# Start-up and tail latency: split first weight unit, early g_mix vectors in their own PSUM step, PE warm-up, respaced early adds, rebalanced final scaling

A Trainium2 kernel in raw Bass, reviewed for correctness before it was run.

## The reference

~~~python
import math
import jax
import jax.numpy as jnp
from jax import lax
import numpy as np
D_MODEL = 1024
BATCH = 1
SEQ = 256
DEPTH = 2
MEM_LEN = 256
POOL_WIDTH = D_MODEL // 2
POOL_GROUPS = 4
POOL_WINDOWS = (2, 4, 8, 16)
POOL_GROUP_IN = POOL_WIDTH // POOL_GROUPS
POOL_GROUP_OUT = D_MODEL // POOL_GROUPS
CONV_WIDTH = D_MODEL // 2
CONV_KERNEL = 31
IN_COLS = POOL_WIDTH + 2 * CONV_WIDTH + 2 * D_MODEL
N_XHEADS = 4
XHEAD_DIM = D_MODEL // N_XHEADS
D_FF = 2816
N_EXPERTS = 8
TOP_K = 2
N_DENSE = (DEPTH + 1) // 2
N_MOE = DEPTH // 2
EPS = 1e-6
kernel_name = "hybrid_pool_conformer_xattn_moe_trunk"
def rmsnorm(x, g):
    xf = x.astype(jnp.float32)
    y = xf * lax.rsqrt(jnp.mean(xf * xf, axis=-1, keepdims=True) + EPS)
    return (y * g.astype(jnp.float32)).astype(x.dtype)
def layernorm(x, g, b):
    xf = x.astype(jnp.float32)
    mu = jnp.mean(xf, axis=-1, keepdims=True)
    var = jnp.mean(jnp.square(xf - mu), axis=-1, keepdims=True)
    y = (xf - mu) * lax.rsqrt(var + EPS)
    return (y * g.astype(jnp.float32) + b.astype(jnp.float32)).astype(x.dtype)
def causal_multiscale_pool(u, w_pool, pool_scale):
    B, S, _ = u.shape
    ug = u.reshape(B, S, POOL_GROUPS, POOL_GROUP_IN).astype(jnp.float32)
    cs = jnp.cumsum(ug, axis=1)
    t = jnp.arange(1, S + 1, dtype=jnp.float32)
    outs = []
    for g, w in enumerate(POOL_WINDOWS):
        c = cs[:, :, g]
        lag = jnp.pad(c, ((0, 0), (w, 0), (0, 0)))[:, :S]
        cnt = jnp.minimum(t, float(w))[None, :, None]
        outs.append((c - lag) / cnt - ug[:, :, g])
    pooled = jnp.stack(outs, axis=2).astype(u.dtype)
    y = jnp.einsum('bsgc,gcd->bsgd', pooled, w_pool)
    return y.reshape(B, S, D_MODEL) * pool_scale
def conformer_conv(v, w_dw, b_dw, ln_g, ln_b, w_pw):
    a, b = jnp.split(v, 2, axis=-1)
    u = a * jax.nn.sigmoid(b)
    u = lax.conv_general_dilated(
        u, w_dw, window_strides=(1,), padding=[(CONV_KERNEL - 1, 0)],
        dimension_numbers=('NWC', 'WIO', 'NWC'),
        feature_group_count=CONV_WIDTH) + b_dw
    u = jax.nn.silu(layernorm(u, ln_g, ln_b))
    return u @ w_pw
def memory_cross_attention(h, m, w_q, w_kv, w_o):
    B, S, _ = h.shape
    M = m.shape[1]
    q = (h @ w_q).reshape(B, S, N_XHEADS, XHEAD_DIM)
    k, v = jnp.split(m @ w_kv, 2, axis=-1)
    k = k.reshape(B, M, N_XHEADS, XHEAD_DIM)
    v = v.reshape(B, M, N_XHEADS, XHEAD_DIM)
    s = jnp.einsum('bshd,bmhd->bhsm', q, k).astype(jnp.float32) * (XHEAD_DIM ** -0.5)
    p = jax.nn.softmax(s, axis=-1).astype(v.dtype)
    o = jnp.einsum('bhsm,bmhd->bshd', p, v).reshape(B, S, D_MODEL)
    return o @ w_o
def swiglu(h, w_gu, w_down):
    g, u = jnp.split(h @ w_gu, 2, axis=-1)
    return (jax.nn.silu(g) * u) @ w_down
def moe_swiglu(h, w_router, b_router, w_gu, w_down):
    B, S, D = h.shape
    tok = h.reshape(B * S, D)
    logits = tok.astype(jnp.float32) @ w_router.astype(jnp.float32) + b_router.astype(jnp.float32)
    top_v, top_i = lax.top_k(logits, TOP_K)
    gates = jax.nn.softmax(top_v, axis=-1)
    combine = jnp.sum(jax.nn.one_hot(top_i, N_EXPERTS, dtype=jnp.float32) * gates[..., None], axis=1)
    out = jnp.zeros((B * S, D), jnp.float32)
    for e in range(N_EXPERTS):
        out = out + combine[:, e:e + 1] * swiglu(tok, w_gu[e], w_down[e]).astype(jnp.float32)
    return out.reshape(B, S, D).astype(h.dtype)
def setup_inputs(seed: int = 0) -> dict:
    key = jax.random.key(seed)
    ks = iter(jax.random.split(key, 32))
    f32 = jnp.float32
    def w(shape, fan_in):
        return jax.random.normal(next(ks), shape, f32) * (fan_in ** -0.5)
    def gain(shape):
        return 1.0 + 0.01 * jax.random.normal(next(ks), shape, f32)
    def bias(shape):
        return 0.01 * jax.random.normal(next(ks), shape, f32)
    return {
        "x": jax.random.normal(next(ks), (BATCH, SEQ, D_MODEL), f32),
        "mem": jax.random.normal(next(ks), (BATCH, MEM_LEN, D_MODEL), f32),
        "g_mix": gain((DEPTH, D_MODEL)),
        "w_in": w((DEPTH, D_MODEL, IN_COLS), D_MODEL),
        "w_pool": w((DEPTH, POOL_GROUPS, POOL_GROUP_IN, POOL_GROUP_OUT), POOL_GROUP_IN),
        "pool_scale": 1.0 + 0.02 * jax.random.normal(next(ks), (DEPTH, D_MODEL), f32),
        "w_dw": w((DEPTH, CONV_KERNEL, 1, CONV_WIDTH), CONV_KERNEL),
        "b_dw": bias((DEPTH, CONV_WIDTH)),
        "conv_ln_g": gain((DEPTH, CONV_WIDTH)),
        "conv_ln_b": bias((DEPTH, CONV_WIDTH)),
        "w_conv_out": w((DEPTH, CONV_WIDTH, D_MODEL), CONV_WIDTH),
        "w_mix_out": w((DEPTH, D_MODEL, D_MODEL), D_MODEL),
        "g_xattn": gain((DEPTH, D_MODEL)),
        "g_mem": gain((DEPTH, D_MODEL)),
        "w_xq": w((DEPTH, D_MODEL, D_MODEL), D_MODEL),
        "w_xkv": w((DEPTH, D_MODEL, 2 * D_MODEL), D_MODEL),
        "w_xo": w((DEPTH, D_MODEL, D_MODEL), D_MODEL),
        "g_ffn": gain((DEPTH, D_MODEL)),
        "w_ffn_gu": w((N_DENSE, D_MODEL, 2 * D_FF), D_MODEL),
        "w_ffn_down": w((N_DENSE, D_FF, D_MODEL), D_FF),
        "w_router": w((N_MOE, D_MODEL, N_EXPERTS), D_MODEL),
        "b_router": bias((N_MOE, N_EXPERTS)),
        "w_moe_gu": w((N_MOE, N_EXPERTS, D_MODEL, 2 * D_FF), D_MODEL),
        "w_moe_down": w((N_MOE, N_EXPERTS, D_FF, D_MODEL), D_FF),
        "g_final": gain((D_MODEL,)),
    }
def reference(x, mem, g_mix, w_in, w_pool, pool_scale, w_dw, b_dw, conv_ln_g, conv_ln_b,
              w_conv_out, w_mix_out, g_xattn, g_mem, w_xq, w_xkv, w_xo, g_ffn,
              w_ffn_gu, w_ffn_down, w_router, b_router, w_moe_gu, w_moe_down, g_final):
    split_at = [POOL_WIDTH, POOL_WIDTH + 2 * CONV_WIDTH]
    for i in range(DEPTH):
        h = rmsnorm(x, g_mix[i])
        u_pool, v_conv, gate_logits = jnp.split(h @ w_in[i], split_at, axis=-1)
        gate_pool, gate_conv = jnp.split(jax.nn.sigmoid(gate_logits), 2, axis=-1)
        y_pool = causal_multiscale_pool(u_pool, w_pool[i], pool_scale[i])
        y_conv = conformer_conv(v_conv, w_dw[i], b_dw[i], conv_ln_g[i], conv_ln_b[i], w_conv_out[i])
        x = x + (gate_pool * y_pool + gate_conv * y_conv) @ w_mix_out[i]
        h = rmsnorm(x, g_xattn[i])
        m = rmsnorm(mem, g_mem[i])
        x = x + memory_cross_attention(h, m, w_xq[i], w_xkv[i], w_xo[i])
        h = rmsnorm(x, g_ffn[i])
        if i % 2 == 0:
            x = x + swiglu(h, w_ffn_gu[i // 2], w_ffn_down[i // 2])
        else:
            x = x + moe_swiglu(h, w_router[i // 2], b_router[i // 2], w_moe_gu[i // 2], w_moe_down[i // 2])
    return rmsnorm(x, g_final)
_drawn_inputs = setup_inputs
def setup_inputs(seed=0):
    import zlib
    import numpy as np
    out = dict(_drawn_inputs(seed))
    spreads = {}
    factors = {'g_mix': 3.067,
     'conv_ln_g': 6.317,
     'conv_ln_b': 4.026,
     'g_xattn': 8.0,
     'g_mem': 8.0,
     'g_final': 185.002,
     'g_ffn': 8.0,
     'b_router': 64.0}
    for name, (base, spread) in spreads.items():
        noise = np.random.default_rng([zlib.crc32(name.encode()), seed]).standard_normal(out[name].shape)
        drawn = base * np.exp(spread * noise) if base else spread * noise
        out[name] = jnp.asarray(drawn.astype(out[name].dtype))
    for name, factor in factors.items():
        out[name] = (out[name] * factor).astype(out[name].dtype)
    return out
~~~

## The kernel before

This version passed the check below.

Parts that the change does not touch are left out, as marked.

~~~python
import math
from contextlib import ExitStack
import concourse.bass as bass
from concourse import mybir
F32 = mybir.dt.float32
F32R = mybir.dt.float32r
I32 = mybir.dt.int32
ALU = mybir.AluOpType
ACT = mybir.ActivationFunctionType
X_AXIS = mybir.AxisListType.X
P = 128
EPS = 1e-6
UNIT = 2048
RING_A = 4
RING_M = 11
HL = 3
class BankPlan:
    def __init__(self):
        self.used = [0] * 8
        self.of = {}
        self.before = {}
        self.last = [None] * 8
    def add(self, label, bank):
        self.used[bank] += 1
        assert label not in self.of, label
        self.of[label] = (bank, self.used[bank])
# ... lines 27 to 61 left out
def trunk(nc, x, mem, g_mix, w_in, w_pool, pool_scale, w_dw, b_dw, conv_ln_g, conv_ln_b, w_conv_out,
          w_mix_out, g_xattn, g_mem, w_xq, w_xkv, w_xo, g_ffn, w_ffn_gu, w_ffn_down, w_router,
          b_router, w_moe_gu, w_moe_down, g_final, out):
    DEPTH, D = g_mix.shape
    S = x.shape[1]
    KC = D // P
    NT = S // P
    CW = w_dw.shape[3]
    CC = CW // P
    TAPS = w_dw.shape[1]
    PAD = TAPS - 1
    WINDOWS = (2, 4, 8, 16)
    PPAD = max(WINDOWS)
    NH = 4
    HD = D // NH
    FF = w_ffn_down.shape[1]
    FB = 256
    NB = FF // FB
    NE = w_moe_gu.shape[1]
    VROWS = 4 * DEPTH * KC + DEPTH * KC + 3 * DEPTH * CC
    assert (D, S, CW, DEPTH, NE) == (1024, 256, 512, 2, 8) and NB * FB == FF and VROWS <= P
    units = stream_plan(DEPTH, NB)
    NA = len(units)
    index = {u: n for n, u in enumerate(units)}
    MW = [1024, 1024, 512, 256]
    MB = len(MW)
    assert sum(MW) == FF
    F0 = [sum(MW[:b]) for b in range(MB)]
    PIECES = [(b, h) for b in range(MB) for h in range(max(1, MW[b] // 512))]
    MP = len(PIECES)
    piece = {bh: n for n, bh in enumerate(PIECES)}
    before_block = [sum(c < b for c, h in PIECES) for b in range(MB)]
    moe = expert_units(MW)
    NM = len(moe)
    assert NM % RING_M == 0 and NM % HL == 0
    plan = BankPlan()
    plan.add(("vec",), 0)
    def norm_id(kind, L):
        return {"mix": (0, 4), "mem": (1, 1), "xattn": (2, 5), "ffn": (3, 6), "final": (7, 7)}[kind][L]
    def plan_norm(kind, L, at=(4, 5, 6, 7), pieces=range(4)):
        for b in pieces:
            plan.add(("norm", norm_id(kind, L), b), at[b])
    V_BANK, COUT_BANK, MIX_BANK = (6, 0), 2, (6, 4)
    plan_norm("mix", 0)
    for (kind, L, j) in units:
        if kind in ("a", "b"):
# ... lines 108 to 163 left out
    GATHER_BANK = (0, 1, 5, 6)
# ... lines 165 to 168 left out
    G_BANK, U_BANK, HT_BANK = (0, 5), (1, 6), (2, 7)
    ROWS_BANK = (6, 1)
    SC_BANK = (0, 5, 2, 6)
# ... lines 172 to 190 left out
    with ExitStack() as ctx:
        def sb(name, shape, dt=F32):
            return ctx.enter_context(nc.sbuf_tensor(name, shape, dt))
        def sem(name):
            return ctx.enter_context(nc.semaphore(name))
        bank = [ctx.enter_context(nc.psum_tensor(f"bank{b}", [P, 512], F32)) for b in range(8)]
# ... lines 197 to 229 left out
        WH = sb("WH", [P, HL, UNIT], F32R)
        WL = sb("WL", [P, HL, UNIT], F32R)
        xs = sb("xs", [P, NT, D])
        xn = sb("xn", [P, NT, D])
        def share(*users):
            made = []
            for tensors in users:
                with ExitStack() as scope:
                    made += [scope.enter_context(nc.sbuf_tensor(n, s, d)) for n, s, d in tensors]
# ... lines 239 to 251 left out
        XH = sb("XH", [P, KC, S], F32R)
        XL = sb("XL", [P, KC, S], F32R)
# ... lines 254 to 261 left out
        PM = sb("PM", [P, NT, P])
# ... lines 263 to 266 left out
        PT = XH[:, 0:NT, P:2 * P]
# ... lines 268 to 297 left out
        xrows = nc.dram_tensor("xrows", [2 * NE * P, D], F32).ap()
# ... lines 299 to 303 left out
        GC = {"mix": 0, "xattn": DEPTH * KC, "mem": 2 * DEPTH * KC, "ffn": 3 * DEPTH * KC}
# ... lines 305 to 340 left out
        zero_ready, rq_ready, lgT_ready = sem("zero_ready"), sem("rq_ready"), sem("lgT_ready")
        zeros_set, xrows_zero, ebase_set, dispatch, xrows_out, xg_in, gate_pair = (sem(n) for n in (
            "zeros_set", "xrows_zeroed", "expert_bases", "dispatch", "rows_dispatched", "rows_loaded",
            "gate_pair"))
        y_out, y_stored, early_go, early_in, early_add = (sem(n) for n in (
            "y_evicted", "y_stored", "early_go", "early_in", "early_added"))
        nit_ready, cur_ready, PM_ready, PMr_ready, PT_ready, g_hi, g_lo, y_hi, y_lo, out_ready, stored = (
            sem(n) for n in ("nit_ready", "cur_ready", "PM_ready", "PMr_ready", "PT_ready", "gather_hi",
                             "gather_lo", "y_hi", "y_lo", "out_ready", "stored"))
        gained, out_scaled = sem("gained"), sem("out_scaled")
        ROUTE_DIFF, ROUTE_RANK, ROUTE_COUNT = 10, 13, 16
        DISPATCH_STEPS = 20
        POOL_STEPS = 2 + 5 * CC
        def full(label):
            b, k = plan.of[label]
            return bank_full[b], k
        def upto(turn, each, first):
            return turn * each + first
        def mfull(label, turn):
# ... lines 360 to 403 left out
            if label:
                b, k = per.of[label]
                return bank_full[b], upto(turn, per.used[b], off * per.used[b] + base[b] + k)
            return unit_used, upto(turn, used_per, off * used_per + used_base + moe_used[i % NM])
        XN = {("mix", 0): 0, ("mem", 0): 1, ("mix", 1): 2, ("ffn", 1): 3}
        def xadd(L, stage, i):
            return 12 * L + {"mix": 0, "xo": 4, "ffn": 8}[stage] + i + 1
        def read(label):
            kind, *r = label
            if kind == "vec":
                return vec_ready, 1
            if kind == "norm":
                N, b = r
                return (ht_hi if N == norm_id("mem", 0) else ht_lo), 4 * N + b + 1
            if kind == "logitsT":
                return lgT_ready, 1
            if kind in ("logits", "rank", "count", "gather"):
                return {"logits": (sel_ready, 4),
                        "rank": (route, ROUTE_RANK), "count": (route, ROUTE_COUNT),
                        "gather": (g_lo, r[0] + 1 if r else 0)}[kind]
            L = r[0]
# ... lines 425 to 472 left out
        def gu_src(w, j):
            v = w.rearrange("(k p) (s f) -> p k s f", p=P, s=2)
            return v[:, 4 * (j % 2):4 * (j % 2) + 4, :, (j // 2) * FB:(j // 2) * FB + FB]
        def wdst(kind, slot):
            r = raw[slot]
            if kind in ("a", "b", "pin", "gate", "k", "q"):
# ... lines 479 to 488 left out
        def rows_T(b):
            return bank[ROWS_BANK[b]][:, :].rearrange("p (c s) -> p c s", c=4)
        def width(n):
            return 1024 if n < NA and units[n][0] == "wpool" else UNIT
        block = ctx.enter_context(nc.Block())
        @block.sync
        def _(sp):
            for t in range(NT):
                sp.dma_start(xs[:, t, :], x[0].rearrange("(t p) d -> p t d", p=P)[:, t]).then_inc(x_in[t], 16)
            sp.dma_start(wdst("a", 0), wsrc(*units[0])).then_inc(raw_landed[0], 16)
            r = 0
            for src in (g_mix, g_xattn, g_mem, g_ffn, pool_scale, b_dw, conv_ln_g, conv_ln_b):
                v = src.rearrange("l (k p) -> (l k) p", p=P)
                sp.dma_start(rows[r:r + v.shape[0], 0, :], v).then_inc(rows_in, 16)
                r += v.shape[0]
            sp.dma_start(rows[0:TAPS * CC, 1:1 + DEPTH, :],
                         w_dw.rearrange("l k o (c p) -> (k o c) l p", p=P)).then_inc(rows_in, 16)
            sp.dma_start(brow[:, :], b_router).then_inc(rows_in, 16)
            for n, (kind, L, j) in list(enumerate(units))[1:]:
                if n >= RING_A:
                    sp.wait_ge(lo_ready, n - RING_A + 1)
                dst, src = wdst(kind, n % RING_A), wsrc(kind, L, j)
                if kind == "gu":
                    for s in range(2):
                        sp.dma_start(dst[:, :, s, :], src[:, :, s, :]).then_inc(raw_landed[n % RING_A], 16)
                else:
                    sp.dma_start(dst, src).then_inc(raw_landed[n % RING_A], 16)
            def load_expert_unit(e, i):
                kind, b, q = moe[i]
                s = i % RING_M
                if kind == "down":
                    w = w_moe_down[0].rearrange("e (b k p) n -> e b p k n", k=2, p=P)
                    src = w[bass.ds(e, 1), F0[b] // 256 + q].rearrange("o p k n -> (o p) k n")
                    sp.dma_start(wdst("down", s), src).then_inc(raw_landed[s], 16)
                    return
                w = w_moe_gu[0].rearrange("e (k p) (s f) -> e p k s f", p=P, s=2)
                f0, fw = F0[b], MW[b]
                if kind == "gu":
                    ks = KC * 128 // fw
                    dst = raw[s].rearrange("p (k s f) -> p k s f", s=2, f=fw)
                    for h in range(2):
                        src = w[bass.ds(e, 1), :, ks * q:ks * q + ks, h, f0:f0 + fw].rearrange("o p k f -> (o p) k f")
                        sp.dma_start(dst[:, :, h, :], src).then_inc(raw_landed[s], 16)
                else:
                    h = 0 if kind == "g" else 1
                    src = w[bass.ds(e, 1), :, 2 * q:2 * q + 2, h, f0:f0 + fw].rearrange("o p k f -> (o p) k f")
                    sp.dma_start(raw[s].rearrange("p (k f) -> p k f", k=2), src).then_inc(raw_landed[s], 16)
            last_dense = {i: max(n for n in range(NA) if n % RING_A == i) for i in range(RING_A)}
            for i in (0, 3, 1, 4, 5, 2, *range(6, RING_M)):
                if i < RING_A:
                    sp.wait_ge(lo_ready, last_dense[i] + 1)
                elif i == RING_A:
                    sp.wait_ge(s_lo, CC * DEPTH)
# ... lines 542 to 578 left out
        LANDS = {"gu": 32}
# ... lines 580 to 707 left out
        def _(act):
            a = nc.scalar
            def hi(n):
                if n >= NA:
                    i = n - NA
                    act.wait_ge(raw_landed[i % RING_M], landed_base[i % RING_M] + moe_landed[i])
                else:
                    act.wait_ge(raw_landed[n % RING_A], dense_landed[n])
                if n >= HL:
                    act.wait_ge(*through(n - HL))
                s = raw[n % RING_A] if n < NA else raw[(n - NA) % RING_M]
                a.activation(WH[:, n % HL, 0:width(n)], s[:, 0:width(n)], ACT.Copy).then_inc(hi_ready, 1)
            def squares(N, src, pieces, ready):
                for i, (m, t) in enumerate(pieces):
                    act.wait_ge(*ready(i, t))
                    ms = slice(m * 512, m * 512 + 512)
                    a.activation(xn[:, t, ms], src[:, t, ms], ACT.Square, scale=D ** -0.5,
                                 accum_out=ss[:, N, t, m:m + 1]).then_inc(sq_done, 1)
            BY_HALF = [(m, t) for m in range(2) for t in range(NT)]
            BY_TILE = [(m, t) for t in range(NT) for m in range(2)]
            def norm_hi(kind, L, pieces=range(4)):
                N = norm_id(kind, L)
                for b in pieces:
                    act.wait_ge(*full(("norm", N, b)))
                    ps = bk(("norm", N, b))[:, :].rearrange("p (c s) -> p c s", c=2)
                    for c in range(2):
# ... lines 734 to 738 left out
                        lambda i, t: (x_add, xadd(L, stage, 2 * m + i)))
            def v_copies(L, m):
                for t in range(NT):
                    act.wait_ge(*full(("v", L, m, t)))
                    a.activation(v_sb[:, t, m * 512:m * 512 + 512], bk(("v", L, m, t))[:, :],
                                 ACT.Copy).then_inc(v_ready, 1)
            def copy_hi(out, in_, full_label, s):
                act.wait_ge(*full(full_label))
                a.activation(out, in_, ACT.Copy).then_inc(s, 1)
            squares(norm_id("mix", 0), xs, BY_TILE, lambda i, t: (x_in[t], 16))
            hi(0)
            act.dma_start(mem_in, mem[0].rearrange("(t p) d -> p t d", p=P)).then_inc(mem_in_s, 16)
            act.wait_ge(vec_ready, 1)
            act.wait_ge(c_one, 1)
            norm_hi("mix", 0)
            act.dma_start(wr[:, :, :], w_router[0].rearrange("(k p) e -> p k e", p=P)).then_inc(router_in, 16)
            hi(1)
            for n, (kind, L, j) in enumerate(units):
                if n < NA - 1 and (kind, j) != ("cout", 1):
                    hi(n + 2)
                if (kind, L, j) == ("a", 0, 0):
                    squares(norm_id("mem", 0), mem_in, BY_TILE, lambda i, t: (mem_in_s, 16))
                if (kind, L, j) == ("a", 0, 1):
                    for b in range(4):
# ... lines 763 to 765 left out
                if kind == "b":
                    if L or j:
                        act.wait_ge(cu_ready, 2 * L + j)
                    act.wait_ge(*full(("b", L, j)))
                    a.activation(sg, bk(("b", L, j))[:, :].rearrange("p (c s) -> p c s", c=2),
                                 ACT.Sigmoid).then_inc(sig_b, 1)
                if kind == "pin":
                    act.wait_ge(*full(("pin", L, j)))
                    if L:
                        act.wait_ge(s_lo, CC * L)
                    a.activation(pu[:, 2 * j:2 * j + 2, PPAD:PPAD + S],
                                 bk(("pin", L, j))[:, :].rearrange("p (c s) -> p c s", c=2),
                                 ACT.Copy).then_inc(pu_ready, 1)
                if kind == "gate":
                    act.wait_ge(*full(("gate", L, j)))
                    a.activation(gates[:, 2 * j:2 * j + 2, :],
                                 bk(("gate", L, j))[:, :].rearrange("p (c s) -> p c s", c=2),
                                 ACT.Sigmoid).then_inc(gate_ready, 1)
                if (kind, L, j) in (("b", 0, 1), ("gu", 0, 5)):
                    ML = 0 if kind == "b" else 1
                    act.wait_ge(ht_hi, 4 * norm_id("mem", 0) + 4)
                    for c in range(KC):
                        a.activation(mTh[:, c, :], memT[:, c, :], ACT.Copy,
                                     scale=gcol("mem", ML, c)).then_inc(mT_hi, 1)
                if kind == "gate" and j == 5:
                    act.wait_ge(pool_step, POOL_STEPS * (L + 1))
                    a.activation(SH[:, 0:4:2, :], s1[:, 0:4:2, PPAD:PPAD + S], ACT.Copy).then_inc(pooled_hi, 1)
                    a.activation(SH[:, 1:4:2, :], s2[:, 0:3:2, PPAD:PPAD + S], ACT.Copy).then_inc(pooled_hi, 1)
                if kind == "k":
                    act.wait_ge(*full(("k", L, j)))
                    a.activation(kT[:, 2 * j:2 * j + 2, :],
                                 bk(("k", L, j))[:, :].rearrange("p (c s) -> p c s", c=2),
                                 ACT.Copy).then_inc(kT_ready, 1)
                if (kind, j) == ("v", 0):
                    act.wait_ge(cen_ready, L + 1)
                    a.activation(sqc, acc, ACT.Square).then_inc(csq_ready, 1)
                    a.activation(unused[:, 2 * L:2 * L + 1], ones[:, 0:1], ACT.Sqrt)
                if kind == "v" and j == 1:
# ... lines 804 to 807 left out
                    for c in range(CC):
                        act.wait_ge(cnorm, CC * L + c + 1)
                        a.activation(sgc[:, c, :], acc[:, c, :], ACT.Silu, bias=col(LB0, L, CC, c),
                                     scale=col(LG0, L, CC, c)).then_inc(csilu, 1)
                        if c:
                            act.wait_ge(csilu, CC * L + c)
                            a.activation(SH[:, c - 1, :], sgc[:, c - 1, :], ACT.Copy).then_inc(s_hi, 1)
                    act.wait_ge(csilu, CC * L + CC)
                    a.activation(SH[:, CC - 1, :], sgc[:, CC - 1, :], ACT.Copy).then_inc(s_hi, 1)
                if kind == "cout":
                    for b in (2 * j, 2 * j + 1):
# ... lines 819 to 821 left out
                        a.activation(XH[:, 2 * b:2 * b + 2, :], gates[:, 8 + 2 * b:10 + 2 * b, :],
                                     ACT.Copy).then_inc(z_hi, 1)
                if (kind, j) in (("mix", 2), ("q", 0)):
                    norm_hi("xattn", L, (0, 1) if kind == "mix" else (2, 3))
# ... lines 826 to 904 left out
            def turn_scalar(turn, last):
# ... lines 906 to 918 left out
                def hT_hi_m(b):
                    for h in range(max(1, MW[b] // 512)):
                        act.wait_ge(*mfull(("hT", b, h), turn))
                        w = min(MW[b], 512)
                        a.activation(hThm[:, h * 512:h * 512 + w], mbk(("hT", b, h))[:, 0:w],
                                     ACT.Copy).then_inc(hT_hi, 1)
                def rows_hi(b):
                    act.wait_ge(*mfull(("rowsT", b), turn))
                    a.activation(XH[:, 4 * b:4 * b + 4, 0:P], rows_T(b), ACT.Copy).then_inc(g_hi, 1)
                for i, (kind, b, q) in enumerate(moe):
                    hi_m(i + 2)
# ... lines 930 to 936 left out
                    if (kind, b, q) == ("down", MB - 2, 0):
                        hT_hi_m(MB - 1)
                        if last:
                            act.wait_ge(*mfull(("rowsT", 0), turn))
                            a.activation(PT, bank[ROWS_BANK[0]][:, 0:S].rearrange("p (t s) -> p t s", t=NT),
                                         ACT.Copy).then_inc(PT_ready, 1)
                        else:
                            rows_hi(0)
                    if (kind, b, q) == ("down", MB - 2, 1) and not last:
                        rows_hi(1)
                    if (kind, b) == ("down", MB - 1):
                        act.wait_ge(y_stored, upto(turn, 16, 16))
                        for m in range(2):
                            act.wait_ge(*mfull(("y", m), turn))
                            if last:
                                a.activation(yh[:, m, :], bank[3 + m][:, :], ACT.Copy).then_inc(y_hi, 1)
                            else:
                                a.activation(ysb[:, m * 512:m * 512 + 512], bank[3 + m][:, :],
                                             ACT.Copy).then_inc(y_out, 1)
            with act.Fori(0, n) as it:
                act.wait_ge(tab_ready, it + 1)
                a.activation(cnts[:, 3:4], cnts[:, 2:3], ACT.Silu).then_inc(tab_ready, 1)
                turn_scalar(it, False)
            turn_scalar(n, True)
            squares(norm_id("final", 0), xs, BY_HALF, lambda i, t: (x_add, xadd(1, "ffn", i)))
            act.wait_ge(rstd_ready, norm_id("final", 0) + 1)
            for m in range(2):
                ms = slice(m * 512, m * 512 + 512)
                act.wait_ge(gained, 2 * m + 1)
                a.activation(xn[:, 0, ms], xs[:, 0, ms], ACT.Copy, scale=rs[:, norm_id("final", 0), 0:1]
                             ).then_inc(out_scaled, 1)
                act.wait_ge(out_scaled, m + 1)
                act.dma_start(out[0].rearrange("(t p) d -> p t d", p=P)[:, 0, ms], xn[:, 0, ms]).then_inc(stored, 16)
        @block.vector
        def _(dve):
            v = nc.vector
            dve.wait_ge(c_cnt0, 1 + CC)
            v.reciprocal(icnt[:, :, :], m16[:, :, :]).then_inc(c_cnt, 1)
            def lo(n):
                dve.wait_ge(hi_ready, n + 1)
                s = raw[n % RING_A] if n < NA else raw[(n - NA) % RING_M]
                w = width(n)
                v.tensor_tensor(WL[:, n % HL, 0:w], s[:, 0:w], WH[:, n % HL, 0:w].bitcast(F32),
                                ALU.subtract).then_inc(lo_ready, 1)
            def norm_var(N):
                dve.wait_ge(sq_done, 4 * N + 4)
                v.scalar_tensor_tensor(vv[:, N, :], ss[:, N, :, 0], EPS, ss[:, N, :, 1], ALU.add,
                                       ALU.add).then_inc(var_ready, 1)
            def norm_scale(N, src):
                norm_var(N)
                dve.wait_ge(rstd_ready, N + 1)
                for t in range(NT):
                    v.tensor_scalar(xn[:, t], src[:, t], rs[:, N, t:t + 1], None, ALU.mult).then_inc(xn_ready, 1)
            def norm_lo(kind, L, pieces=range(4)):
                N = norm_id(kind, L)
# ... lines 992 to 1016 left out
                                               ALU.mult, ALU.add).then_inc(conv_step, 1)
                    conv_n[0] += 1
            def add_x(L, stage, kind, halves):
                for m in halves:
                    for t in range(NT):
                        label = (kind, L, m, t)
                        dve.wait_ge(*full(label))
                        v.tensor_tensor(xs[:, t, m * 512:m * 512 + 512], xs[:, t, m * 512:m * 512 + 512],
                                        bk(label)[:, :], ALU.add).then_inc(x_add, 1)
            norm_scale(norm_id("mix", 0), xs)
            lo(0)
            dve.wait_ge(*full(("vec",)))
            v.tensor_copy(vec[:, 0:VROWS], bank[0][:, 0:VROWS]).then_inc(c_cnt, 1)
            v.tensor_copy(bias[:, :], bank[0][:, 504:504 + NE]).then_inc(c_cnt, 1)
            v.tensor_copy(vec[:, VROWS:], bank[0][:, P:P + DEPTH * TAPS * CC]).then_inc(vec_ready, 1)
            dve.wait_ge(vec_ready, 1)
            dve.wait_ge(c_cnt, 3)
            norm_lo("mix", 0)
            lo(1)
            for n, (kind, L, j) in enumerate(units):
                if n < NA - 1 and (kind, j) not in (("cout", 1), ("q", 0)):
                    lo(n + 2)
                if (kind, L, j) == ("a", 0, 0):
                    norm_scale(norm_id("mem", 0), mem_in)
                    dve.sem_inc(ht_lo, 4)
                if kind == "b":
                    dve.wait_ge(sig_b, 2 * L + j + 1)
                    dve.wait_ge(*full(("a", L, j)))
                    dve.wait_ge(c_pad, 2)
                    v.tensor_tensor(cu[:, 2 * j:2 * j + 2, PAD:PAD + S],
                                    bk(("a", L, j))[:, :].rearrange("p (c s) -> p c s", c=2), sg,
                                    ALU.mult).then_inc(cu_ready, 1)
                    conv_taps(L, 5)
                if (kind, j) == ("a", 1):
                    conv_taps(L, 7)
                if kind == "pin":
                    conv_taps(L, 4 if (L, j) == (0, 0) else 8)
                if kind == "gate":
                    conv_taps(L, 8)
                if (kind, L, j) in (("pin", 0, 0), ("gu", 0, 5)):
                    ML = 0 if kind == "pin" else 1
                    for c in range(KC):
                        dve.wait_ge(mT_hi, 8 * ML + c + 1)
                        v.scalar_tensor_tensor(mTl[:, c, :], memT[:, c, :], gcol("mem", ML, c),
                                               mTh[:, c, :].bitcast(F32), ALU.mult,
                                               ALU.subtract).then_inc(mT_lo, 1)
                if kind == "gate" and j == 5:
                    dve.wait_ge(pooled_hi, 2 * L + 1)
                    v.tensor_tensor(SL[:, 0:4:2, :], s1[:, 0:4:2, PPAD:PPAD + S],
                                    SH[:, 0:4:2, :].bitcast(F32), ALU.subtract).then_inc(pooled_lo, 1)
                    dve.wait_ge(pooled_hi, 2 * L + 2)
                    v.tensor_tensor(SL[:, 1:4:2, :], s2[:, 0:3:2, PPAD:PPAD + S],
                                    SH[:, 1:4:2, :].bitcast(F32), ALU.subtract).then_inc(pooled_lo, 1)
                if kind == "wpool":
                    for b in range(4):
                        dve.wait_ge(*full(("wpool", L, b)))
                        for c in range(2):
                            k = 2 * b + c
# ... lines 1075 to 1079 left out
                if (kind, j) == ("v", 0):
                    dve.wait_ge(*full(("mean", L)))
                    v.scalar_tensor_tensor(acc, bank[4][:, 0:S].unsqueeze(1).to_broadcast([P, CC, S]),
                                           -1.0 / CW, acc, ALU.mult, ALU.add).then_inc(cen_ready, 1)
                if (kind, j) == ("v", 1):
                    dve.wait_ge(*full(("var", L)))
                    v.tensor_scalar(sqc[:, 1, :], bank[5][:, 0:S], 1.0 / CW, EPS, ALU.mult, ALU.add).then_inc(cvar, 1)
                    dve.wait_ge(cstd, L + 1)
# ... lines 1088 to 1116 left out
                if (kind, j) == ("q", 1):
                    N = norm_id("xattn", L)
# ... lines 1119 to 1162 left out
                if (kind, L, j) == ("xo", 1, 3):
                    N = norm_id("ffn", 1)
# ... lines 1165 to 1264 left out
            def turn_vector(turn, last):
# ... lines 1266 to 1282 left out
                def gated(b, h, label, up):
# ... lines 1284 to 1286 left out
                    v.tensor_tensor(hhm[:, hs], sgm[:, hs], up, ALU.mult).then_inc(h_ready, 1)
                def add_early(p):
                    j, m = divmod(p, 2)
                    t = j % NT
# ... lines 1291 to 1297 left out
                for i, (kind, b, q) in enumerate(moe):
# ... lines 1299 to 1313 left out
                    if (kind, b, q) == ("down", MB - 2, 1) and not last:
                        rows_lo(1)
                    if last and (kind, b, q) == ("u", 0, 0):
                        v.tensor_copy(cur[:, 0, :], slotT[:, :, bass.ds(n, 1)].rearrange("p t o -> p (t o)")
                                      ).then_inc(cur_ready, 1)
                        dve.wait_ge(cur_ready, 1)
                        for t in range(NT):
                            ins = v.tensor_scalar(PM[:, t, :], iota[:, :], cur[:, 0, t:t + 1], None, ALU.is_equal)
                        ins.then_inc(PM_ready, 1)
                    if last and 16 <= i < 24:
                        add_early(i - 16)
                    if last and (kind, b) == ("down", MB - 1):
                        for m in range(2):
                            dve.wait_ge(y_hi, m + 1)
                            v.tensor_tensor(yl[:, m, :], bank[3 + m][:, :], yh[:, m, :].bitcast(F32),
                                            ALU.subtract).then_inc(y_lo, 1)
            with dve.Fori(0, n) as it:
                turn_vector(it, False)
            turn_vector(n, True)
            dve.wait_ge(early_add, 4 * NT)
# ... lines 1334 to 1336 left out
                dve.wait_ge(*scattered(r, n))
                xv = xs[:, t, m * 512:m * 512 + 512]
                v.scalar_tensor_tensor(xv, bank[SC_BANK[r]][:, :], cur[:, 1, t:t + 1], xv,
                                       ALU.mult, ALU.add).then_inc(x_add, 1)
            N = norm_id("final", 0)
            dve.wait_ge(gfin_in, 16)
            for r in range(4):
                m, t = divmod(r, 2)
                dve.wait_ge(sq_done, 4 * N + r + 1)
                if r == 3:
                    norm_var(N)
                xv = xs[:, t, m * 512:m * 512 + 512].rearrange("p (c s) -> p c s", c=4)
                v.tensor_tensor(xv, xv, fin_gain[:, 4 * m:4 * m + 4, :], ALU.mult).then_inc(gained, 1)
            dve.wait_ge(rstd_ready, N + 1)
            dve.wait_ge(gained, 4)
            for m in range(2):
                ms = slice(m * 512, m * 512 + 512)
                v.tensor_scalar(xn[:, 1, ms], xs[:, 1, ms], rs[:, N, 1:2], None, ALU.mult).then_inc(out_ready, 1)
        @block.tensor
        def _(pe):
            te = nc.tensor
            def claim(label):
                if plan.before[label]:
                    pe.wait_ge(*read(plan.before[label]))
                return bank[plan.of[label][0]]
            def done(ins, label):
                ins.then_inc(bank_full[plan.of[label][0]], 1)
            def mm3(out, ah, al, bh, bl, start, stop):
                te.matmul(out, ah, bh, start=start, stop=False)
                te.matmul(out, ah, bl, start=False, stop=False)
                return te.matmul(out, al, bh, start=False, stop=stop)
            def split(n):
                pe.wait_ge(lo_ready, n + 1)
                return WH[:, n % HL, :], WL[:, n % HL, :]
            def to_feature_major(kind, L, src, ready, pieces=range(4)):
                for b in pieces:
                    label = ("norm", norm_id(kind, L), b)
# ... lines 1374 to 1380 left out
                    done(ins, label)
            def norm_T(kind, L):
                to_feature_major(kind, L, xn, lambda t: (xn_ready, 2 * XN[kind, L] + t + 1))
            def x_T(kind, L, stage, m):
# ... lines 1385 to 1388 left out
                    for b in pieces:
                        for c in range(2):
                            k = 2 * b + c
                            ins = te.transpose(ps[b][:, c * S + t * P:c * S + t * P + P],
                                               xs[:, t, k * P:k * P + P], ident[:, :])
                        if t == NT - 1:
                            done(ins, ("norm", N, b))
            pe.wait_ge(c_id, 2)
            pe.wait_ge(c_one, 1)
            norm_T("mix", 0)
            pe.wait_ge(rows_in, 16 * (8 + 1 + 1))
            ps = claim(("vec",))
            te.transpose(ps[:, 0:VROWS], rows[0:VROWS, 0, :], ident[0:VROWS, 0:VROWS])
            R = TAPS * CC
            for L in range(DEPTH):
                te.transpose(ps[:, P + L * R:P + L * R + R], rows[0:R, 1 + L, :], ident[0:R, 0:R])
            done(te.matmul(ps[:, 504:504 + NE], ones[0:1, :], brow[0:1, :], start=True, stop=True), ("vec",))
            def feature_major(n, label, right_h, right_l, k_chunks, cols, ready=None):
                wh, wl = split(n)
                wh = wh.rearrange("p (k n) -> p k n", k=k_chunks)
                wl = wl.rearrange("p (k n) -> p k n", k=k_chunks)
                for ct in range(cols // P):
                    if ct % 2 == 0:
                        lab = label(ct // 2)
                        ps = claim(lab)
                    o = ps[:, (ct % 2) * S:(ct % 2) * S + S]
                    cs = slice(ct * P, ct * P + P)
                    for k in range(k_chunks):
                        if ready and ct == 0:
                            pe.wait_ge(*ready(k))
                        ins = mm3(o, wh[:, k, cs], wl[:, k, cs], right_h[:, k, :], right_l[:, k, :],
                                  k == 0, k == k_chunks - 1)
                    if ct % 2 == 1:
                        done(ins, lab)
            def q_part(L, j, c, chunks):
                wh, wl = split(index["q", L, j])
                wh = wh.rearrange("p (k n) -> p k n", k=KC)
                wl = wl.rearrange("p (k n) -> p k n", k=KC)
                ps = claim(("q", L, j)) if (c, chunks[0]) == (0, 0) else bk(("q", L, j))
                for k in chunks:
# ... lines 1429 to 1432 left out
                if (c, chunks[-1]) == (1, KC - 1):
                    done(ins, ("q", L, j))
            def token_major(n, kind, L, j, left_h, left_l, ready=None):
                wh, wl = split(n)
                wh = wh.rearrange("p (k n) -> p k n", k=4)
# ... lines 1438 to 1448 left out
                                  kk == 0, kk == KC - 1)
                    if kh == 1:
                        done(ins, label)
                if kh == 0:
                    ins.then_inc(unit_used, 1)
            for n, (kind, L, j) in enumerate(units):
                if kind in ("a", "b", "pin", "gate"):
                    feature_major(n, lambda i: (kind, L, j), XH, XL, KC, 256, (kind, j) == ("a", 0) and
                                  (lambda k: (ht_lo, 4 * norm_id("mix", L) + k // 2 + 1)))
                    if (kind, L, j) == ("b", 0, 0):
                        norm_T("mem", 0)
                elif kind == "wpool":
                    pe.wait_ge(pooled_lo, 2 * L + 2)
                    wh, wl = split(n)
                    for b in range(4):
                        ps = claim((kind, L, b))
                        for c in range(2):
                            cs = slice(b * 256 + c * P, b * 256 + c * P + P)
                            ins = mm3(ps[:, c * S:c * S + S], wh[:, cs], wl[:, cs], SH[:, b, :], SL[:, b, :],
# ... lines 1468 to 1480 left out
                elif kind == "v":
                    token_major(n, kind, L, j, mTh, mTl)
                    if j == 0:
                        pe.wait_ge(conv_step, (L + 1) * TAPS * CC)
                        ps = claim(("mean", L))
                        for c in range(CC):
# ... lines 1487 to 1594 left out
            N = norm_id("ffn", 1)
# ... lines 1596 to 1751 left out
_INS = ["x", "mem", "g_mix", "w_in", "w_pool", "pool_scale", "w_dw", "b_dw", "conv_ln_g", "conv_ln_b",
        "w_conv_out", "w_mix_out", "g_xattn", "g_mem", "w_xq", "w_xkv", "w_xo", "g_ffn", "w_ffn_gu",
        "w_ffn_down", "w_router", "b_router", "w_moe_gu", "w_moe_down", "g_final"]
def kernel(**inputs):
# ... lines 1756 to 1760 left out
    for name in _INS:
        a = np.ascontiguousarray(inputs[name])
        arrays[f"in_{name}"] = a
        args.append(nc.dram_tensor(f"in_{name}", a.shape, mybir.dt.from_np(a.dtype), kind="ExternalInput").ap())
    out = nc.dram_tensor("out", inputs["x"].shape, F32, kind="ExternalOutput").ap()
# ... lines 1766 to 1769 left out
~~~

## The change

The change shortens the head and tail of the trunk. At the start only the g_mix rows are transposed before the first norm, and the other vectors follow after the first matmul unit. The first weight unit arrives, splits and is consumed in two halves, ScalarE and VectorE each scale one token tile, and dummy matmuls warm the PE. At the end the early expert adds are spread over quieter units, the variance is computed one step sooner, and VectorE takes one more quarter of the output scaling.

~~~diff
--- before.py
+++ after.py
@@ -13,8 +13,10 @@
 UNIT = 2048
 RING_A = 4
 RING_M = 11
 HL = 3
+EARLY_AT = (13, 14, 17, 18, 21, 22, 25, 26)
+WARM_UP = 8
 class BankPlan:
     def __init__(self):
         self.used = [0] * 8
         self.of = {}
@@ -94,9 +96,10 @@
     moe = expert_units(MW)
     NM = len(moe)
     assert NM % RING_M == 0 and NM % HL == 0
     plan = BankPlan()
-    plan.add(("vec",), 0)
+    plan.add(("vec",), 3)
+    plan.add(("vec2",), 3)
     def norm_id(kind, L):
         return {"mix": (0, 4), "mem": (1, 1), "xattn": (2, 5), "ffn": (3, 6), "final": (7, 7)}[kind][L]
     def plan_norm(kind, L, at=(4, 5, 6, 7), pieces=range(4)):
         for b in pieces:
@@ -346,8 +349,10 @@
             "y_evicted", "y_stored", "early_go", "early_in", "early_added"))
         nit_ready, cur_ready, PM_ready, PMr_ready, PT_ready, g_hi, g_lo, y_hi, y_lo, out_ready, stored = (
             sem(n) for n in ("nit_ready", "cur_ready", "PM_ready", "PMr_ready", "PT_ready", "gather_hi",
                              "gather_lo", "y_hi", "y_lo", "out_ready", "stored"))
+        first_half, hi_half, lo_half, gmix_in, x1_scaled = (sem(n) for n in (
+            "first_half", "hi_half", "lo_half", "gmix_in", "x1_scaled"))
         gained, out_scaled = sem("gained"), sem("out_scaled")
         ROUTE_DIFF, ROUTE_RANK, ROUTE_COUNT = 10, 13, 16
         DISPATCH_STEPS = 20
         POOL_STEPS = 2 + 5 * CC
@@ -409,10 +414,10 @@
         def xadd(L, stage, i):
             return 12 * L + {"mix": 0, "xo": 4, "ffn": 8}[stage] + i + 1
         def read(label):
             kind, *r = label
-            if kind == "vec":
-                return vec_ready, 1
+            if kind in ("vec", "vec2"):
+                return vec_ready, 1 if kind == "vec" else 4
             if kind == "norm":
                 N, b = r
                 return (ht_hi if N == norm_id("mem", 0) else ht_lo), 4 * N + b + 1
             if kind == "logitsT":
@@ -494,11 +499,13 @@
         @block.sync
         def _(sp):
             for t in range(NT):
                 sp.dma_start(xs[:, t, :], x[0].rearrange("(t p) d -> p t d", p=P)[:, t]).then_inc(x_in[t], 16)
-            sp.dma_start(wdst("a", 0), wsrc(*units[0])).then_inc(raw_landed[0], 16)
-            r = 0
-            for src in (g_mix, g_xattn, g_mem, g_ffn, pool_scale, b_dw, conv_ln_g, conv_ln_b):
+            sp.dma_start(rows[0:DEPTH * KC, 0, :], g_mix.rearrange("l (k p) -> (l k) p", p=P)).then_inc(gmix_in, 16)
+            sp.dma_start(wdst("a", 0)[:, 0:4], wsrc(*units[0])[:, 0:4]).then_inc(first_half, 16)
+            sp.dma_start(wdst("a", 0)[:, 4:8], wsrc(*units[0])[:, 4:8]).then_inc(raw_landed[0], 16)
+            r = DEPTH * KC
+            for src in (g_xattn, g_mem, g_ffn, pool_scale, b_dw, conv_ln_g, conv_ln_b):
                 v = src.rearrange("l (k p) -> (l k) p", p=P)
                 sp.dma_start(rows[r:r + v.shape[0], 0, :], v).then_inc(rows_in, 16)
                 r += v.shape[0]
             sp.dma_start(rows[0:TAPS * CC, 1:1 + DEPTH, :],
@@ -744,14 +751,23 @@
                                  ACT.Copy).then_inc(v_ready, 1)
             def copy_hi(out, in_, full_label, s):
                 act.wait_ge(*full(full_label))
                 a.activation(out, in_, ACT.Copy).then_inc(s, 1)
-            squares(norm_id("mix", 0), xs, BY_TILE, lambda i, t: (x_in[t], 16))
-            hi(0)
+            for t in range(NT):
+                act.wait_ge(x_in[t], 16)
+                a.activation(xn[:, t, :], xs[:, t, :], ACT.Square, scale=D ** -0.5,
+                             accum_out=ss[:, 0, t, 0:1]).then_inc(sq_done, 2)
+            act.wait_ge(first_half, 16)
+            a.activation(WH[:, 0, 0:1024], raw[0][:, 0:1024], ACT.Copy).then_inc(hi_half, 1)
+            act.wait_ge(rstd_ready, 1)
+            a.activation(xn[:, 1, :], xs[:, 1, :], ACT.Copy, scale=rs[:, 0, 1:2]).then_inc(x1_scaled, 1)
             act.dma_start(mem_in, mem[0].rearrange("(t p) d -> p t d", p=P)).then_inc(mem_in_s, 16)
             act.wait_ge(vec_ready, 1)
             act.wait_ge(c_one, 1)
-            norm_hi("mix", 0)
+            norm_hi("mix", 0, (0,))
+            act.wait_ge(raw_landed[0], 16)
+            a.activation(WH[:, 0, 1024:2048], raw[0][:, 1024:2048], ACT.Copy).then_inc(hi_ready, 1)
+            norm_hi("mix", 0, (1, 2, 3))
             act.dma_start(wr[:, :, :], w_router[0].rearrange("(k p) e -> p k e", p=P)).then_inc(router_in, 16)
             hi(1)
             for n, (kind, L, j) in enumerate(units):
                 if n < NA - 1 and (kind, j) != ("cout", 1):
@@ -782,8 +798,9 @@
                                  bk(("gate", L, j))[:, :].rearrange("p (c s) -> p c s", c=2),
                                  ACT.Sigmoid).then_inc(gate_ready, 1)
                 if (kind, L, j) in (("b", 0, 1), ("gu", 0, 5)):
                     ML = 0 if kind == "b" else 1
+                    act.wait_ge(vec_ready, 4)
                     act.wait_ge(ht_hi, 4 * norm_id("mem", 0) + 4)
                     for c in range(KC):
                         a.activation(mTh[:, c, :], memT[:, c, :], ACT.Copy,
                                      scale=gcol("mem", ML, c)).then_inc(mT_hi, 1)
@@ -959,15 +976,17 @@
                 turn_scalar(it, False)
             turn_scalar(n, True)
             squares(norm_id("final", 0), xs, BY_HALF, lambda i, t: (x_add, xadd(1, "ffn", i)))
             act.wait_ge(rstd_ready, norm_id("final", 0) + 1)
-            for m in range(2):
-                ms = slice(m * 512, m * 512 + 512)
-                act.wait_ge(gained, 2 * m + 1)
-                a.activation(xn[:, 0, ms], xs[:, 0, ms], ACT.Copy, scale=rs[:, norm_id("final", 0), 0:1]
-                             ).then_inc(out_scaled, 1)
-                act.wait_ge(out_scaled, m + 1)
-                act.dma_start(out[0].rearrange("(t p) d -> p t d", p=P)[:, 0, ms], xn[:, 0, ms]).then_inc(stored, 16)
+            ms = slice(0, 512)
+            act.wait_ge(gained, 1)
+            a.activation(xn[:, 0, ms], xs[:, 0, ms], ACT.Copy, scale=rs[:, norm_id("final", 0), 0:1]
+                         ).then_inc(out_scaled, 1)
+            act.wait_ge(out_scaled, 1)
+            act.dma_start(out[0].rearrange("(t p) d -> p t d", p=P)[:, 0, ms], xn[:, 0, ms]).then_inc(stored, 16)
+            act.wait_ge(out_ready, 3)
+            ms = slice(512, 1024)
+            act.dma_start(out[0].rearrange("(t p) d -> p t d", p=P)[:, 0, ms], xn[:, 0, ms]).then_inc(stored, 16)
         @block.vector
         def _(dve):
             v = nc.vector
             dve.wait_ge(c_cnt0, 1 + CC)
@@ -1022,28 +1041,40 @@
                         label = (kind, L, m, t)
                         dve.wait_ge(*full(label))
                         v.tensor_tensor(xs[:, t, m * 512:m * 512 + 512], xs[:, t, m * 512:m * 512 + 512],
                                         bk(label)[:, :], ALU.add).then_inc(x_add, 1)
-            norm_scale(norm_id("mix", 0), xs)
-            lo(0)
+            dve.wait_ge(sq_done, 4)
+            v.tensor_scalar(vv[:, 0, :], ss[:, 0, :, 0], EPS, None, ALU.add).then_inc(var_ready, 1)
+            dve.wait_ge(rstd_ready, 1)
+            v.tensor_scalar(xn[:, 0], xs[:, 0], rs[:, 0, 0:1], None, ALU.mult).then_inc(xn_ready, 2)
+            dve.wait_ge(hi_half, 1)
+            v.tensor_tensor(WL[:, 0, 0:1024], raw[0][:, 0:1024], WH[:, 0, 0:1024].bitcast(F32),
+                            ALU.subtract).then_inc(lo_half, 1)
             dve.wait_ge(*full(("vec",)))
-            v.tensor_copy(vec[:, 0:VROWS], bank[0][:, 0:VROWS]).then_inc(c_cnt, 1)
-            v.tensor_copy(bias[:, :], bank[0][:, 504:504 + NE]).then_inc(c_cnt, 1)
-            v.tensor_copy(vec[:, VROWS:], bank[0][:, P:P + DEPTH * TAPS * CC]).then_inc(vec_ready, 1)
+            v.tensor_copy(vec[:, 0:DEPTH * KC], bank[3][:, 0:DEPTH * KC]).then_inc(vec_ready, 1)
             dve.wait_ge(vec_ready, 1)
-            dve.wait_ge(c_cnt, 3)
-            norm_lo("mix", 0)
+            norm_lo("mix", 0, (0, 1))
+            dve.wait_ge(hi_ready, 1)
+            v.tensor_tensor(WL[:, 0, 1024:2048], raw[0][:, 1024:2048], WH[:, 0, 1024:2048].bitcast(F32),
+                            ALU.subtract).then_inc(lo_ready, 1)
+            norm_lo("mix", 0, (2, 3))
             lo(1)
             for n, (kind, L, j) in enumerate(units):
                 if n < NA - 1 and (kind, j) not in (("cout", 1), ("q", 0)):
                     lo(n + 2)
                 if (kind, L, j) == ("a", 0, 0):
+                    dve.wait_ge(*full(("vec2",)))
+                    R0 = DEPTH * KC
+                    v.tensor_copy(vec[:, R0:VROWS], bank[3][:, R0:VROWS]).then_inc(vec_ready, 1)
+                    v.tensor_copy(bias[:, :], bank[3][:, 504:504 + NE]).then_inc(vec_ready, 1)
+                    v.tensor_copy(vec[:, VROWS:], bank[3][:, P:P + DEPTH * TAPS * CC]).then_inc(vec_ready, 1)
                     norm_scale(norm_id("mem", 0), mem_in)
                     dve.sem_inc(ht_lo, 4)
                 if kind == "b":
                     dve.wait_ge(sig_b, 2 * L + j + 1)
                     dve.wait_ge(*full(("a", L, j)))
                     dve.wait_ge(c_pad, 2)
+                    dve.wait_ge(vec_ready, 4)
                     v.tensor_tensor(cu[:, 2 * j:2 * j + 2, PAD:PAD + S],
                                     bk(("a", L, j))[:, :].rearrange("p (c s) -> p c s", c=2), sg,
                                     ALU.mult).then_inc(cu_ready, 1)
                     conv_taps(L, 5)
@@ -1319,10 +1350,10 @@
                         dve.wait_ge(cur_ready, 1)
                         for t in range(NT):
                             ins = v.tensor_scalar(PM[:, t, :], iota[:, :], cur[:, 0, t:t + 1], None, ALU.is_equal)
                         ins.then_inc(PM_ready, 1)
-                    if last and 16 <= i < 24:
-                        add_early(i - 16)
+                    if last and i in EARLY_AT:
+                        add_early(EARLY_AT.index(i))
                     if last and (kind, b) == ("down", MB - 1):
                         for m in range(2):
                             dve.wait_ge(y_hi, m + 1)
                             v.tensor_tensor(yl[:, m, :], bank[3 + m][:, :], yh[:, m, :].bitcast(F32),
@@ -1342,17 +1373,17 @@
             dve.wait_ge(gfin_in, 16)
             for r in range(4):
                 m, t = divmod(r, 2)
                 dve.wait_ge(sq_done, 4 * N + r + 1)
-                if r == 3:
+                if r == 2:
                     norm_var(N)
                 xv = xs[:, t, m * 512:m * 512 + 512].rearrange("p (c s) -> p c s", c=4)
                 v.tensor_tensor(xv, xv, fin_gain[:, 4 * m:4 * m + 4, :], ALU.mult).then_inc(gained, 1)
             dve.wait_ge(rstd_ready, N + 1)
             dve.wait_ge(gained, 4)
-            for m in range(2):
+            for t, m in ((1, 0), (1, 1), (0, 1)):
                 ms = slice(m * 512, m * 512 + 512)
-                v.tensor_scalar(xn[:, 1, ms], xs[:, 1, ms], rs[:, N, 1:2], None, ALU.mult).then_inc(out_ready, 1)
+                v.tensor_scalar(xn[:, t, ms], xs[:, t, ms], rs[:, N, t:t + 1], None, ALU.mult).then_inc(out_ready, 1)
         @block.tensor
         def _(pe):
             te = nc.tensor
             def claim(label):
@@ -1394,18 +1425,27 @@
                         if t == NT - 1:
                             done(ins, ("norm", N, b))
             pe.wait_ge(c_id, 2)
             pe.wait_ge(c_one, 1)
-            norm_T("mix", 0)
-            pe.wait_ge(rows_in, 16 * (8 + 1 + 1))
+            pe.wait_ge(x_in[0], 16)
+            for i in range(WARM_UP):
+                te.matmul(bank[2][:, 0:P], ident[:, :], ident[:, :], start=True, stop=True)
+            pe.wait_ge(gmix_in, 16)
             ps = claim(("vec",))
-            te.transpose(ps[:, 0:VROWS], rows[0:VROWS, 0, :], ident[0:VROWS, 0:VROWS])
-            R = TAPS * CC
-            for L in range(DEPTH):
-                te.transpose(ps[:, P + L * R:P + L * R + R], rows[0:R, 1 + L, :], ident[0:R, 0:R])
-            done(te.matmul(ps[:, 504:504 + NE], ones[0:1, :], brow[0:1, :], start=True, stop=True), ("vec",))
+            R0 = DEPTH * KC
+            done(te.transpose(ps[:, 0:R0], rows[0:R0, 0, :], ident[0:R0, 0:R0]), ("vec",))
+            to_feature_major("mix", 0, xn, lambda t: (x1_scaled, 1) if t else (xn_ready, 1))
+            def other_vectors():
+                pe.wait_ge(gmix_in, 16)
+                pe.wait_ge(rows_in, 16 * (7 + 1 + 1))
+                ps = claim(("vec2",))
+                te.transpose(ps[:, 0:VROWS], rows[0:VROWS, 0, :], ident[0:VROWS, 0:VROWS])
+                R = TAPS * CC
+                for L in range(DEPTH):
+                    te.transpose(ps[:, P + L * R:P + L * R + R], rows[0:R, 1 + L, :], ident[0:R, 0:R])
+                done(te.matmul(ps[:, 504:504 + NE], ones[0:1, :], brow[0:1, :], start=True, stop=True), ("vec2",))
             def feature_major(n, label, right_h, right_l, k_chunks, cols, ready=None):
-                wh, wl = split(n)
+                wh, wl = split(n) if n else (WH[:, 0, :], WL[:, 0, :])
                 wh = wh.rearrange("p (k n) -> p k n", k=k_chunks)
                 wl = wl.rearrange("p (k n) -> p k n", k=k_chunks)
                 for ct in range(cols // P):
                     if ct % 2 == 0:
@@ -1415,8 +1455,10 @@
                     cs = slice(ct * P, ct * P + P)
                     for k in range(k_chunks):
                         if ready and ct == 0:
                             pe.wait_ge(*ready(k))
+                        if (n, ct) == (0, 0) and k % 4 == 0:
+                            pe.wait_ge(*((lo_ready, 1) if k else (lo_half, 1)))
                         ins = mm3(o, wh[:, k, cs], wl[:, k, cs], right_h[:, k, :], right_l[:, k, :],
                                   k == 0, k == k_chunks - 1)
                     if ct % 2 == 1:
                         done(ins, lab)
@@ -1454,8 +1496,10 @@
             for n, (kind, L, j) in enumerate(units):
                 if kind in ("a", "b", "pin", "gate"):
                     feature_major(n, lambda i: (kind, L, j), XH, XL, KC, 256, (kind, j) == ("a", 0) and
                                   (lambda k: (ht_lo, 4 * norm_id("mix", L) + k // 2 + 1)))
+                    if (kind, L, j) == ("a", 0, 0):
+                        other_vectors()
                     if (kind, L, j) == ("b", 0, 0):
                         norm_T("mem", 0)
                 elif kind == "wpool":
                     pe.wait_ge(pooled_lo, 2 * L + 2)
~~~

## The check

The check is the build for the chip, then a run in the instruction-level simulator with its race detector on. The run must end, and the outputs must be finite and agree with the reference within bounds. The ways it can end:

A. it passes
B. a data race: two accesses to the same memory (SBUF, PSUM or DRAM) that nothing orders, a PSUM bank conflict among them
C. a semaphore race: a wait that different increments can meet, or an increment or clear that is not ordered with a wait and can change what the wait sees
D. deadlock or hang: instructions wait on each other for ever, whether the build finds the cycle, the simulator stops, or the run times out
E. NaN or inf turns up in an output or on the way
F. wrong values: finite, but they differ from the reference by more than the check allows
G. a read of memory that was never written or still holds another tile's data, or an access out of bounds
H. the build refuses the kernel: no space, an operand or instruction that the hardware rules do not allow, or a check of the builder such as low-precision accumulation
I. the chip stops the program with an error

## The review, before the run

**Bank 3 and `vec_ready`.**
- PE writes `("vec",)` into columns 0:16. DVE copies them and raises `vec_ready` to 1.
- `claim(("vec2",))` should wait on `read(("vec",))`, which is `vec_ready` 1, before PE overwrites the bank.
- DVE then makes three copies, taking `vec_ready` to 4. The next owner of bank 3 waits for 4 through `read`.
- The rewritten columns 0:16 are not copied again, so ACT's reads of the mix gains never overlap a write of `vec`.
- This deadlocks only if `("a", 0, 0)` itself lives in bank 3, because PE runs it before `other_vectors()`. That bank map is not shown. Moving the vectors off bank 0 suggests unit a's bank was considered.

**Later users of `vec`.**
- ACT waits `vec_ready` 4 before the `mTh` copies.
- DVE waits 4 under `kind == "b"`, before the `cu` write that raises `cu_ready`. Any engine that starts convolution work from `cu_ready` therefore inherits the order.
- `bias` is covered by the same count.
- `c_cnt` now stops at 1. The only visible wait for 3 was removed with it. A hidden wait for 3 would hang, but the reciprocal is the first increment and needs only 1.

**`rows`.**
- `gmix_in` covers rows 0:16. The remaining DMAs number 7 + 1 + 1 = 9, matching `16 * (7 + 1 + 1)`.
- The first transpose reads partitions 0:16, and the DMAs still in flight into plane 0 write partitions 16 and up.

**First weight unit.**
- With 8 chunks of 256 columns, `[:, 0:4]` is exactly `raw[0][:, 0:1024]`.
- Each half has its own DMA semaphore, and `raw_landed[0]` still gets 16 for unit 0.
- The chain is `first_half`, `hi_half`, `lo_half` for the low half and `raw_landed[0]`, `hi_ready`, `lo_ready` for the high half.
- PE waits `lo_half` at k=0 and `lo_ready` at k=4, both in ct=0, so ct=1 is covered.
- SP reloads slot 0 on `lo_ready` 1, which follows every read of both halves.

**Start-up cycle check.**
- DVE's `norm_lo("mix", 0, (0, 1))` needs `ht_hi` 2. ACT raises it after the second-half split, which needs only a DMA.
- DVE then needs `hi_ready` 1, already issued by ACT. PE at k=4 needs `ht_lo` 3, which follows `lo_ready` on DVE. There is no cycle.

**Norm counts.**
- Two squares with +2 give `sq_done` 4, and the mem norm still waits for 8.
- `xn_ready` rises by 2 for tile 0, so the mem norm still produces 3 and 4. Tile 1 uses `x1_scaled`.
- ACT overwrites its own square output in `xn[:, 1]` only after `rstd_ready`, which depends on `sq_done` 4.
- Only `ss[:, 0, :, 0]` is written and only that is read.
- The unusual form is `then_inc(..., 2)` on a compute instruction, a small builder risk.

**Warm-up.** The eight matmuls write bank 2 with start and stop set and are never read. The next writer is PE itself, and readers wait for a later PE completion. `ident` is guarded by `c_id`.

**Tail.**
- At r=2 `norm_var` waits for all four squares, and none of them depends on `gained`.
- DVE writes `xn[:, 1]` first, keeping `out_ready` 1 and 2 for the existing stores. The third write is `xn[:, 0, 512:]`, and ACT waits `out_ready` 3 before storing it.
- The store count is unchanged.

**Early adds.**
- The weight sizes give 22 gate/up units and 11 down units, so NM = 33. All eight indices in `EARLY_AT` are reached, in order, and `early_add` still reaches 8.
- Index 13 is three units earlier than before. This would hang only if the hidden gather needs DVE work from units 14, 15 or 16.

The least trusted place is what is hidden: the first owners of bank 3, the issue point of the early gathers, and any reuse of `rows` gated on `vec_ready` 1. Nothing visible contradicts the change.

A 0.75, B 0.06, C 0.03, D 0.08, E 0.01, F 0.02, G 0.02, H 0.03, I 0.00

Forecast: A

## The result

The version passed the check. It also gave the right result on a Trainium2 chip.

## Which parts matter

Each of these was run through the same check:

- the change without its part at lines 413 to 749 (from `if kind == "vec":`) of the kernel before: was refused by the build ("IndexError: list index out of range /   line 1490, in _: feature_major(n, lambda i: (kind, L, j), XH, XL, KC, 256, (kind, j) == ("a", 0) and /   line 1445, in feature_major: ps = claim(lab)")
- the change without its part at lines 753 to 969 (from `norm_hi("mix", 0)`) of the kernel before: read memory that it had not written, or went out of bounds ("RuntimeError: Attempt to read data for sbuf tensor WH (id: 7) accessed memory that's uninitialized")
- the change without its part at lines 1026 to 1046 (from `norm_scale(norm_id("mix", 0), xs)`) of the kernel before: read memory that it had not written, or went out of bounds ("RuntimeError: Attempt to read data for sbuf tensor ss (id: 40) accessed memory that's uninitialized")

## Why

**Bank 3 in two steps.** In PE order, `("vec",)` is written first, `("a", 0, 0)` runs after the mix-norm transposes, and `other_vectors()` then claims `("vec2",)`. That claim waits for `vec_ready` 1, which DVE raises with its copy of columns `0:DEPTH * KC`, so the second transpose cannot overwrite unread data. Three more copies bring `vec_ready` to 4, the value that `read` gives the next owner.

The run without lines 413 to 749 stopped in `claim(lab)` inside `feature_major` with "IndexError: list index out of range". With the old `if kind == "vec":`, the label `("vec2",)` has an empty `r`, and falling through to `L = r[0]` gives that error. So a unit handled by `feature_major` takes bank 3 after `vec2`. It cannot be `("a", 0, 0)`. That unit stands before `other_vectors()` in PE order, so it would wait for `vec_ready` 4, whose copies on DVE wait for `vec2`, which PE issues after that unit. The full version ended, so no such cycle exists.

Returning 1 for both labels would take from that owner's claim its wait for DVE's three copies (not run).

**Readers of `vec`.** The first copy covers exactly the `g_mix` columns that the mix norm uses. Later readers get `act.wait_ge(vec_ready, 4)` before `mTh` and `dve.wait_ge(vec_ready, 4)` before `cu`. Columns 0 to 15 are not copied again.

**Unit 0 in halves.** Four chunks of 256 columns are `raw[0][:, 0:1024]`. Each half has its own landing semaphore. `raw_landed[0]` still receives 16 for unit 0, so later counts in that slot keep their base. PE waits for `lo_half` at k=0 and `lo_ready` at k=4, and both waits stand in the first column tile.

The run without lines 753 to 969 read unwritten `WH`. That version has neither `hi(0)` nor the write of `WH[:, 0, 1024:2048]`. The first increment of `hi_ready` then comes from `hi(1)`, which writes slot 1. DVE's `dve.wait_ge(hi_ready, 1)` is met, and the next subtraction reads a half that nothing wrote. The count alone does not say which half was written; ACT's program order makes the pairing right. The message names the tensor, not the engine, so the exact reader is read from the code.

**First variance.** Each token tile is now squared in one instruction, its sum going into `ss[:, 0, t, 0:1]`, with `sq_done` raised by 2, so two tiles still give 4 and the later bases `4 * N` hold. The new variance reads only `ss[:, 0, :, 0]`. The run without lines 1026 to 1046 kept the old `norm_scale`, whose `norm_var` adds `ss[:, N, :, 1]`, and it failed on unwritten `ss`. Writer and reader must change together.

**Two engines on `xn`.** PE waits for `xn_ready` 1 for tile 0 and `x1_scaled` 1 for tile 1. Raising `xn_ready` by 2 keeps the mem norm's values at 3 and 4.

**Warm-up.** The matmuls touch bank 2 without raising its `bank_full`, so the plan's counts do not move. In the code shown, later writes to the bank come from the same in-order engine.

**Tail.** `norm_var` at `r == 2` waits for four squares, and no square needs a later `gained`. The third of DVE's scalings into `xn` fills `xn[:, 0, 512:1024]`, and ACT waits for `out_ready` 3 before storing it. `xn[:, 1]` still comes first, so `out_ready` 1 and 2 keep their meaning. Storing at 2 would leave the store unordered with that block's write (not run).

**Not settled.** No run isolates `EARLY_AT`, the warm-up, the PE changes or the vector engine's tail changes. The full pass shows that they hold together, not how much margin each has. The early adds rest on 33 units, with all eight indices below 33, and on the body of `add_early` and the code that feeds it, most of which is left out above.

## On a chip

The version also gave the right result on a Trainium2 chip, so the result above shows no difference between simulator and chip. Whether the warm-up and the respacing save time is open, since no timing is shown. The Trainium skill's page on TensorE says the PE clock depends on activity in a free-running window of about 3.4 µs, so that gain may vary from run to run.

## The review in hindsight

The forecast was right. The deciding step was the `vec_ready` chain: 1 frees the bank for `vec2`, three more copies make 4, and `read` hands 4 to the next owner. The review also followed the halves of unit 0 through both chains of waits and ruled out a start-up cycle between ACT, DVE and PE.

Its main reservation was well placed: "This deadlocks only if `("a", 0, 0)` itself lives in bank 3". The bank map is left out above, and the runs close the point. The run without lines 413 to 749 shows that a `feature_major` unit follows `vec2` in bank 3, and the full run's ending shows that it is not `("a", 0, 0)`.

The doubt about `then_inc(..., 2)` on a compute instruction did not bear out: build, simulator and chip all accepted it. The review noted that "Only `ss[:, 0, :, 0]` is written and only that is read", which is the pairing that the third run broke. On the warm-up it spoke of readers waiting for "a later PE completion"; the sharper reason is that the warm-up leaves `bank_full` untouched, so those waits keep their counts.

## What to carry to other kernels

When one step is split in two, check each shared counter for which instruction makes the awaited increment: without the second-half write, `hi_ready` 1 was still met by `hi(1)`, and unwritten `WH` was read. When a producer starts to fill fewer columns, change its reader in the same step, as the failed run on `ss` shows. When a new label joins a bank plan, check that every lookup knows it and that the release of its bank does not depend on work that stands behind the next user's wait.
